# A change to a kernel

A Trainium2 kernel in raw Bass. Each change is traced through the code before it is run; then its result is given, and at the end why.

## The inputs

From the reference program:

~~~python
D_MODEL = 1024
BATCH = 1
SEQ = 1024
DEPTH = 1
DEC_BATCH = 8
DEC_SEQ = 8
PAST_LEN = 2048
PAGE_SIZE = 128
N_HEADS = 8
N_KV_HEADS = 2
REP = N_HEADS // N_KV_HEADS
HEAD_DIM = 64
ATTN_WIDTH = N_HEADS * HEAD_DIM
KV_WIDTH = N_KV_HEADS * HEAD_DIM
WINDOW = 128
ATTN_BLOCK = WINDOW
ROT_DIM = HEAD_DIM // 4
ROPE_THETA = 500000.0
NEG_INF = -1e30
SSM_WIDTH = D_MODEL - ATTN_WIDTH
SSM_GROUP = 16
N_SSM_GROUPS = SSM_WIDTH // SSM_GROUP
SSM_STATE = 64
IN_WIDTH = ATTN_WIDTH + 2 * KV_WIDTH + SSM_WIDTH
PEER_HEADS = 8
N_KEYS = 128
N_EXPERTS = N_KEYS * N_KEYS
PEER_TOPK = 16
PEER_QDIM = 256
PEER_HALF = PEER_QDIM // 2
PEER_CHUNK = 128
RMS_EPS = 1e-5
kernel_name = 'hymba_swa_s5_peer_step'
~~~

The reference program's inputs, by name, type and shape:

~~~text
x_prompt: float32 [1, 1024, 1024]
x_sample: float32 [8, 8, 1024]
cache_k: float32 [1, 8, 128, 2, 64]
cache_v: float32 [1, 8, 128, 2, 64]
state_ssm_re: float32 [1, 8, 32, 64]
state_ssm_im: float32 [1, 8, 32, 64]
norm_mix: float32 [1, 1024]
w_in: float32 [1, 1024, 1280]
b_in: float32 [1, 1280]
attn_sinks: float32 [1, 8]
ssm_lam_re: float32 [1, 32, 64]
ssm_lam_im: float32 [1, 32, 64]
ssm_log_step: float32 [1, 32]
ssm_b_re: float32 [1, 32, 64, 16]
ssm_b_im: float32 [1, 32, 64, 16]
ssm_c_re: float32 [1, 32, 16, 64]
ssm_c_im: float32 [1, 32, 16, 64]
ssm_d: float32 [1, 512]
ssm_w_glu: float32 [1, 512, 512]
ssm_b_glu: float32 [1, 512]
norm_attn_out: float32 [1, 512]
norm_ssm_out: float32 [1, 512]
w_out: float32 [1, 1024, 1024]
norm_ffn: float32 [1, 1024]
peer_w_query: float32 [1, 1024, 2048]
peer_sub_keys: float32 [1, 8, 2, 128, 128]
peer_u: float32 [1, 16384, 1024]
peer_v: float32 [1, 16384, 1024]
norm_final: float32 [1024]
~~~

## The kernel

This version passes the check below. Parts that the changes do not touch are left out, as marked.

~~~python
from contextlib import ExitStack
import concourse.bass as bass
import numpy as np
from concourse import mybir
F32 = mybir.dt.float32
U32 = mybir.dt.uint32
ALU = mybir.AluOpType
ACT = mybir.ActivationFunctionType
AX = mybir.AxisListType
P = 128
D = 1024
KD = D // P
SEQ, NB, DEC = 1024, 8, 8
NS_ROWS = NB * DEC
PT = SEQ // P
ROWS_PAD = (PT + 1) * P
assert 2 * NS_ROWS == P
PAST = 2048
HEADS, KV, REP, HD = 8, 2, 4, 64
AW = HEADS * HD
W = 128
ROT = HD // 4
HALF = ROT // 2
SW = D - AW
GRP, CH, ST = 32, 16, 64
assert PT % 2 == 0
# ... lines 27 to 30 left out
IN_W = AW + 2 * KV * HD + SW
U_COL = AW + 2 * KV * HD
EH, KEYS, TOPK, QH = 8, 128, 16, 128
EPS = 1e-5
NEG = float(np.float32(-1e30))
SCALE = HD ** -0.5
TWO_PI = 2 * np.pi
# ... lines 38 to 41 left out
class Count:
    def __init__(self, sem, step=1):
        self.sem, self.step = sem, step
        self.first = 2 if step == 1 else 1
    def prime(self, eng):
        assert self.step == 1
        eng.sem_inc(self.sem, 1)
    def mark(self, ins):
        ins.then_inc(self.sem, 16 if self.step >= 16 else 1)
    def of(self, eng, t):
        if isinstance(t, int) and t + self.first <= 0:
            return
        eng.wait_ge(self.sem, (t + self.first) * self.step)
    def held(self, eng, t):
        self.of(eng, t)
        eng.nop(nofuse=True)
class Steps:
    def __init__(self, sem):
        self.sem, self.n = sem, 0
    def mark(self, ins):
        self.n += 1
        ins.then_inc(self.sem, 1)
        return self.n
    def chain(self, eng, ins):
        self.mark(ins)
        eng.wait_ge(self.sem, self.n)
# ... lines 68 to 70 left out
    def sb(self, name, shape, dt=F32):
        return self.ctx.enter_context(self.nc.sbuf_tensor(name, shape, dt))
# ... lines 73 to 81 left out
def bcast(ap, n, dim):
    shape = list(ap.shape)
    return ap.unsqueeze(dim).to_broadcast(shape[:dim] + [n] + shape[dim:])
def mix_tokens(nc, sems, a, s, shared, par):
    with ExitStack() as ctx:
        c = Core(nc, ctx, sems)
        w_in = c.sb("w_in", [P, KD, IN_W])
        w_top, g_attn, ident, half = shared.w_top, shared.g_attn, shared.ident, shared.half
        b_in = c.sb("b_in", [P, IN_W])
        g_mix = c.sb("g_mix", [P, KD])
        sink = c.sb("sink", [P, HEADS])
# ... lines 93 to 96 left out
        xs = c.sb("xs", [P, D])
        xT = c.sb("xT", [P, KD, P])
        pj = c.sb("pj", [P, 2, IN_W])
        rt = c.sb("rt", [P, 4, HEADS + KV, HALF])
        qT = c.sb("qT", [P, REP, P])
        kT = c.sb("kT", [P, 2, P])
        vb = c.sb("vb", [P, 2, P])
# ... lines 104 to 121 stand in the diff
        zeroed = c.sem("zeroed_a")
        x_in = [c.sem("x_in_even"), c.sem("x_in_odd")]
        tables_in, xk_in = c.count("tables_in", 32), c.count("xk_in", 16)
# ... lines 125 to 133 stand in the diff
        def x_is_in(eng, t, p):
            eng.wait_ge(x_in[p], (t - p + 2) * 8)
        def steps(eng, step):
            step(0, 0, first=True)
            with eng.Fori(0, PT // 2 - 1) as i:
                step(i * 2 + 1, 1)
                step(i * 2 + 2, 0)
            step(PT - 1, 1, last=True)
        with nc.Block() as block:
            @block.sync
            def _(sp):
                def load_x(t, p):
                    k["xs_done"].held(sp, t - 2)
                    sp.dma_start(xt[:, p, :], a["x"][bass.ts(t, P), :]).then_inc(x_in[p], 16)
                def load_tables(t, p):
                    k["maxed"].held(sp, t - 2)
                    tables_in.held(sp, t - 1)
                    tables_in.mark(sp.dma_start(rope[:, p, :], a["rope"][bass.ts(t, P), :]))
                    tables_in.mark(sp.dma_start(mask[:, p, :], a["mask"][bass.ts(t, P), :]))
                def load_residual(t, p):
                    xk_in.held(sp, t - 1)
                    xk_in.mark(sp.dma_start(xk[:, p, :], a["x"][bass.ts(t, P), :]))
                def store_x1(t, p):
                    k["x1_done"].held(sp, t)
                    x1_out.mark(sp.dma_start(s["x1"][bass.ts(t, P), :], xk[:, p, :]))
                def store_u(t, p):
                    k["pj_done"].held(sp, t)
                    u_out.held(sp, t - 1)
                    u_out.mark(sp.dma_start(s["u"][bass.ts(t, P), :], pj[:, p, U_COL:]))
                def step(t, p, first=False, last=False):
# ... lines 164 to 166 left out
                    if not first:
                        store_x1(t - 1, 1 - p)
                        x1_out.held(sp, t - 1)
# ... lines 170 to 174 left out
                sp.dma_start(ident[:], a["ident"]).then_inc(weights, 16)
                sp.dma_start(g_mix[:], a["g_mix"]).then_inc(weights, 16)
                sp.dma_start(half[:], a["minus_half"]).then_inc(weights, 16)
                sp.dma_start(b_in[:], a["b_in"].to_broadcast([P, IN_W])).then_inc(weights, 16)
                w_rows = a["w_in"].rearrange("(k p) n -> p k n", p=P)
                for b in (2, 0, 1):
                    lo, hi = W_COLS[b]
                    sp.dma_start(w_in[:, :, lo:hi], w_rows[:, :, lo:hi]).then_inc(w_in_in[b], 16)
                    if b == 2:
                        par.load(sp, a)
# ... lines 185 to 191 stand in the diff
                sp.dma_start(shared.vc[:], a["cache_v"].rearrange("b j n -> j b n")).then_inc(shared.caches_in, 16)
                sp.dma_start(shared.mask_s[:], a["mask_s"]).then_inc(shared.caches_in, 16)
                sp.dma_start(shared.sink_s[:], a["sink_s"]).then_inc(shared.caches_in, 16)
                steps(sp, step)
                k["roped"].held(sp, PT)
                sp.dma_start(a["new_k_prompt"], pj[:, 1, AW:AW + KV * HD]).then_inc(kept, 16)
                sp.dma_start(a["new_v_prompt"], pj[:, 1, AW + KV * HD:U_COL]).then_inc(kept, 16)
                sp.dma_start(s["pj"], pj[0:NS_ROWS, 0, 0:U_COL]).then_inc(kept, 16)
                store_x1(PT - 1, 1)
                sp.wait_ge(kept, 16 * 3)
                x1_out.held(sp, PT - 1)
# ... lines 203 to 209 stand in the diff
                    mid.mark(pool.tensor_scalar(ms, src, 1.0 / width, EPS, ALU.mult, ALU.add))
                    mid.held(pool, t)
                    done.mark(pool.tensor_tensor(out, ms, half[:], ALU.pow))
                def rstd_x(t):
# ... lines 214 to 220 stand in the diff
                    cos = bcast(rope[:, p, 0:HALF], HEADS + KV, 1)
                    sin = bcast(rope[:, p, HALF:], HEADS + KV, 1)
                    tables_in.held(pool, t)
                    k["pj_done"].held(pool, t)
                    k["roped"].held(pool, t - 1)
                    pool.tensor_tensor(rt[:, 0], x1, cos, ALU.mult)
                    pool.tensor_tensor(rt[:, 1], x2, sin, ALU.mult)
                    pool.tensor_tensor(rt[:, 2], x2, cos, ALU.mult)
                    k["rope_mul"].mark(pool.tensor_tensor(rt[:, 3], x1, sin, ALU.mult))
                    k["rope_mul"].held(pool, t)
# ... lines 231 to 243 stand in the diff
                rstd_x(0)
                rstd_x(1)
                rotate(0, 0)
                steps(pool, step)
# ... lines 248 to 255 stand in the diff
                    k["msx_done"].of(act, t - 1)
                    k["ssx_done"].mark(nc.scalar.activation(xs[:], xt[:, p, :], ACT.Square, accum_out=ssx))
                def step(t, p, first=False, last=False):
# ... lines 259 to 267 stand in the diff
                    for h in range(HEADS):
                        nc.scalar.activation(pr[:, h, :], sc[:, h, :], ACT.Exp, bias=nm[:, h:h + 1],
                                             accum_out=rs[:, h:h + 1])
                    k["probs_done"].mark(nc.scalar.activation(es, sd, ACT.Exp))
                    if not last:
                        squares(t + 2, p)
                    k["p_turned"].of(act, t)
                    k["weighed"].of(act, t - 1)
                    nc.scalar.activation(ptr[:, 0:4, :].rearrange("p a n -> p (a n)"), SCf[:, 0:512], ACT.Copy)
                    k["ptr_act"].mark(nc.scalar.activation(
                        ptr[:, 4:8, :].rearrange("p a n -> p (a n)"), SCf[:, 512:1024], ACT.Copy))
                squares(0, 0)
# ... lines 280 to 289 stand in the diff
                    k["ssx_done"].of(dve, t)
                    x_is_in(dve, t, p)
                    k["xs_done"].mark(nc.vector.tensor_scalar(xs[:], xt[:, p, :], rsx, None, ALU.mult))
                def take_columns(t):
                    k["x_turned"].of(dve, t)
                    k["projected"].of(dve, t - 1)
                    for b in range(2):
                        ins = nc.vector.tensor_tensor(
                            xT[:, 4 * b:4 * b + 4, :], PJ[:, b, :].rearrange("p (k n) -> p k n", n=P),
                            bcast(g_mix[:, 4 * b:4 * b + 4], P, 2), ALU.mult)
                    k["xT_done"].mark(ins)
                def take_projection(t, p):
                    k["projected"].of(dve, t)
                    u_out.of(dve, t - 2)
                    k["v_kept"].of(dve, t - 2)
# ... lines 305 to 346 stand in the diff
                    for h in range(HEADS):
                        ins = nc.vector.tensor_tensor_reduce(
# ... lines 349 to 364 stand in the diff
                        par.input_matrices(nc, dve)
                    take_projection(t + 1, 1 - p)
                    k["p_turned"].of(dve, t)
                    k["weighed"].of(dve, t - 1)
                    nc.vector.tensor_copy(ptr[:, 8:12, :].rearrange("p a n -> p (a n)"), SCf[:, 1024:1536])
                    k["ptr_dve"].mark(nc.vector.tensor_copy(
                        ptr[:, 12:16, :].rearrange("p a n -> p (a n)"), SCf[:, 1536:2048]))
                dve.wait_ge(weights, 16 * N_W)
                normalise(0, 0)
                take_columns(0)
                par.on_vector(nc, dve)
# ... lines 376 to 388 stand in the diff
                    k["pj_done"].of(pe, t - 1)
                    for j in range(KD):
                        ins = nc.tensor.transpose(PJ[:, j // 4, (j % 4) * P:(j % 4 + 1) * P],
                                                  xs[:, j * P:(j + 1) * P], ident[:])
                    k["x_turned"].mark(ins)
                def project(t):
                    k["xT_done"].of(pe, t)
                    for b in (2, 0, 1):
                        lo, hi = W_COLS[b]
                        if isinstance(t, int) and t == 0:
                            pe.wait_ge(w_in_in[b], 16)
                        if b == 0:
                            k["x1_done"].of(pe, t - 2)
                        for j in range(KD):
# ... lines 403 to 413 stand in the diff
                        for j in range(AW // P):
                            ins = nc.tensor.matmul(PJ[:, b, :], aT[:, j, :], w_top[:, j, 512 * b:512 * b + 512],
                                                   start=(j == 0), stop=(j == AW // P - 1))
                    k["mixed"].mark(ins)
                def step(t, p, first=False, last=False):
                    k["roped"].of(pe, t)
                    k["ptr_act"].of(pe, t - 1)
                    k["ptr_dve"].of(pe, t - 1)
                    for r in range(REP):
                        nc.tensor.transpose(QK[:, r * P:(r + 1) * P], pj[:, p, r * P:(r + 1) * P], ident[:])
# ... lines 424 to 443 stand in the diff
                            n = 2 * h + w
                            ins = nc.tensor.transpose(SCf[:, n * P:(n + 1) * P], pr[:, h, w * W:(w + 1) * W], ident[:])
                    k["p_turned"].mark(ins)
# ... lines 447 to 465 stand in the diff
    def __init__(self, core, phase):
        self.core, self.phase, self.sems = core, phase, {}
    def __getitem__(self, name):
        if name not in self.sems:
            self.sems[name] = self.core.sem(f"{self.phase}_{name}")
        return self.sems[name]
def mix_samples(nc, sems, a, s, shared):
    with ExitStack() as ctx:
        c = Core(nc, ctx, sems)
        w_top, g_attn, ident, half = shared.w_top, shared.g_attn, shared.ident, shared.half
        R, NK = NS_ROWS, W + DEC
        qkv = c.sb("qkv_s", [R, U_COL])
        kc, vc, mask, sink = shared.kc, shared.vc, shared.mask_s, shared.sink_s
        xr = c.sb("xr_s", [R, D])
        vn = c.sb("vn", [DEC, NB, P])
        qT = c.sb("qT_s", [P, NB, REP, DEC])
        kT = c.sb("kT_s", [P, NB, NK])
        sc = c.sb("sc_s", [P, 4, NK])
        pr = c.sb("pr_s", [P, 4, NK])
        ptb = c.sb("ptb", [P, 4, P])
        ptn = c.sb("ptn", [DEC, 4, P])
        small = c.sb("small_s", [P, 8, 4])
        stat = c.sb("stat_s", [P, 4])
        oS = c.sb("o_s", [P, 4, HD])
        at = c.sb("at_s", [R, AW])
        at2 = c.sb("at2_s", [R, AW])
        aT = c.sb("aT_s", [P, AW // P, R])
        mx, nm, sd, es, rs, den, rden = (small[:, i, :] for i in range(7))
        ss, ms, rstd = (stat[0:R, i:i + 1] for i in range(3))
        TR = c.ps("TR", [P, 512])
        KB = c.ps("KB", [P, NB, P])
        SS = c.ps("SS", [P, KV, 512])
        PO = c.ps("PO", [P, 2, 512])
        ev = Once(c, "s")
        xr_in = c.sem("xr_in_s")
        vn_in, qkv_in, back_in, stores = c.sem("vn_in"), c.sem("qkv_in"), c.sem("back_in"), c.sem("stores_s")
        def back(eng, hf):
            eng.wait_ge(ev["o_out"], 16)
# ... lines 504 to 510 stand in the diff
            def _(sp):
                sp.dma_start(qkv[:], s["pj"]).then_inc(qkv_in, 16)
                sp.dma_start(vn[:], s["pj"][:, AW + KV * HD:U_COL].rearrange("(b i) n -> i b n", i=DEC)).then_inc(vn_in, 16)
                sp.dma_start(xr[:], a["x"][SEQ:SEQ + R, :]).then_inc(xr_in, 16)
                for n, lo in (("k", AW), ("v", AW + KV * HD)):
                    out = a[f"new_{n}_sample"]
                    sp.dma_start(out[:, 0:W - DEC, :], a[f"cache_{n}"][:, DEC:W, :]).then_inc(stores, 16)
                    sp.dma_start(out[:, W - DEC:W, :], s["pj"][:, lo:lo + KV * HD].rearrange("(b i) n -> b i n", i=DEC)).then_inc(stores, 16)
# ... lines 519 to 526 left out
            def _(pool):
                pool.wait_ge(ev["ss"], 1)
                pool.tensor_scalar(ms, ss, 1.0 / AW, EPS, ALU.mult, ALU.add).then_inc(ev["ms"], 1)
                pool.wait_ge(ev["ms"], 1)
                pool.tensor_tensor(rstd, ms, half[0:R, :], ALU.pow).then_inc(ev["rstd"], 1)
            @block.scalar
            def _(act):
                act.wait_ge(ev["q_turned"], 1)
                nc.scalar.activation(qT[:], TR[:, 0:REP * R].rearrange("p (r b i) -> p b r i", r=REP, i=DEC), ACT.Copy)
                nc.scalar.activation(kT[:, :, W:NK], TR[:, REP * R:5 * R].rearrange("p (b i) -> p b i", i=DEC),
                                     ACT.Copy).then_inc(ev["qT"], 1)
                act.wait_ge(ev["shifted"], 1)
                for n in range(4):
                    nc.scalar.activation(pr[:, n, :], sc[:, n, :], ACT.Exp, bias=nm[:, n:n + 1], accum_out=rs[:, n:n + 1])
                nc.scalar.activation(es, sd, ACT.Exp).then_inc(ev["probs"], 1)
                act.wait_ge(ev["p_turned"], 1)
                nc.scalar.activation(ptb[:].rearrange("p n m -> p (n m)"), KB[:, 0:4, :].rearrange("p n m -> p (n m)"),
                                     ACT.Copy).then_inc(ev["ptb"], 1)
                nc.scalar.activation(ptn[:].rearrange("p n m -> p (n m)"),
                                     KB[0:DEC, 4:8, :].rearrange("p n m -> p (n m)"), ACT.Copy).then_inc(ev["ptn"], 1)
                back(act, 1)
            @block.vector
            def _(dve):
# ... lines 550 to 552 left out
                dve.wait_ge(ev["scored"], 1)
                for g in range(KV):
                    for hf in range(2):
                        n = 2 * g + hf
                        ins = nc.vector.tensor_tensor_reduce(
                            sc[:, n, :], SS[:, g, hf * NK:(hf + 1) * NK], mask[:], SCALE, sink[:, g:g + 1],
                            ALU.add, ALU.max, mx[:, n:n + 1])
                ins.then_inc(ev["maxed"], 1)
                dve.wait_ge(ev["maxed"], 1)
                nc.vector.tensor_scalar(nm, mx, -1.0, None, ALU.mult)
                nc.vector.tensor_tensor(sd.rearrange("p (g f) -> p g f", g=KV), bcast(sink[:], 2, 2),
                                        mx.rearrange("p (g f) -> p g f", g=KV), ALU.subtract).then_inc(ev["shifted"], 1)
                dve.wait_ge(ev["probs"], 1)
                nc.vector.tensor_tensor(den, rs, es, ALU.add).then_inc(ev["den"], 1)
                dve.wait_ge(ev["den"], 1)
                nc.vector.reciprocal(rden, den).then_inc(ev["rden"], 1)
                dve.wait_ge(ev["rden"], 1)
                dve.wait_ge(ev["weighed"], 1)
                nc.vector.tensor_tensor(oS[:], PO[:, 0, 0:4 * HD].rearrange("p (n d) -> p n d", d=HD),
                                        bcast(rden, HD, 2), ALU.mult).then_inc(ev["o_done"], 1)
                dve.wait_ge(xr_in, 16)
                dve.wait_ge(back_in, 16 * NB * KV)
                nc.vector.tensor_tensor_reduce(at2[:], at[:], at[:], 1.0, 0.0, ALU.mult, ALU.add, ss).then_inc(ev["ss"], 1)
                dve.wait_ge(ev["ss"], 1)
                dve.wait_ge(ev["rstd"], 1)
                nc.vector.tensor_scalar(at2[:], at[:], rstd, None, ALU.mult).then_inc(ev["at2"], 1)
                dve.wait_ge(ev["a_turned"], 1)
                nc.vector.tensor_tensor(aT[:], TR[:, 0:4 * R].rearrange("p (k n) -> p k n", n=R), bcast(g_attn[:], R, 2),
                                        ALU.mult).then_inc(ev["aT"], 1)
                dve.wait_ge(ev["mixed"], 1)
                for b in range(2):
                    row = xr[:, 512 * b:512 * b + 512]
                    ins = nc.vector.tensor_tensor(row, PO[0:R, b, :], row, ALU.add)
                ins.then_inc(ev["x1"], 1)
            @block.tensor
            def _(pe):
                pe.wait_ge(qkv_in, 16)
                for r in range(5):
                    ins = nc.tensor.transpose(TR[:, r * R:(r + 1) * R], qkv[:, r * P:(r + 1) * P], ident[0:R, 0:R])
                ins.then_inc(ev["q_turned"], 1)
                pe.wait_ge(shared.caches_in, 16 * 4)
                for b in range(NB):
                    ins = nc.tensor.transpose(KB[:, b, :], kc[:, b, :], ident[:])
# ... lines 596 to 598 left out
                for g in range(KV):
                    for b in range(NB):
                        row = 32 * (b % 4)
                        ins = nc.tensor.matmul(SS[row:row + 32, g, (b // 4) * NK:(b // 4 + 1) * NK],
                                               qT[g * HD:(g + 1) * HD, b].rearrange("p r i -> p (r i)"),
                                               kT[g * HD:(g + 1) * HD, b, :], start=True, stop=True)
                ins.then_inc(ev["scored"], 1)
                pe.wait_ge(ev["probs"], 1)
                for n in range(4):
                    nc.tensor.transpose(KB[:, n, :], pr[:, n, 0:W], ident[:])
                for n in range(4):
                    ins = nc.tensor.transpose(KB[0:DEC, 4 + n, :], pr[:, n, W:NK], ident[:])
                ins.then_inc(ev["p_turned"], 1)
# ... lines 612 to 614 left out
                for b in range(NB):
                    for g in range(KV):
                        n, row = 2 * g + b // 4, 32 * (b % 4)
                        out = PO[row:row + 32, 0, n * HD:(n + 1) * HD]
                        nc.tensor.matmul(out, ptb[:, n, row:row + 32], vc[:, b, g * HD:(g + 1) * HD], start=True, stop=False)
                        ins = nc.tensor.matmul(out, ptn[:, n, row:row + 32], vn[:, b, g * HD:(g + 1) * HD],
                                               start=False, stop=True)
                ins.then_inc(ev["weighed"], 1)
                pe.wait_ge(ev["at2"], 1)
                for j in range(AW // P):
                    ins = nc.tensor.transpose(TR[:, j * R:(j + 1) * R], at2[:, j * P:(j + 1) * P], ident[0:R, 0:R])
                ins.then_inc(ev["a_turned"], 1)
                pe.wait_ge(ev["aT"], 1)
                for b in range(2):
                    for j in range(AW // P):
                        ins = nc.tensor.matmul(PO[0:R, b, :], aT[:, j, :], w_top[:, j, 512 * b:512 * b + 512],
                                               start=(j == 0), stop=(j == AW // P - 1))
                ins.then_inc(ev["mixed"], 1)
def mul(eng, st, dst, x, y, t1, t2, part):
    if part == 0:
        eng.tensor_tensor(t1, x[0], y[0], ALU.mult)
        st.chain(eng, eng.tensor_tensor(t2, x[1], y[1], ALU.mult))
        st.chain(eng, eng.tensor_tensor(dst, t1, t2, ALU.subtract))
        return
    eng.tensor_tensor(t1, x[0], y[1], ALU.mult)
    st.chain(eng, eng.tensor_tensor(t2, x[1], y[0], ALU.mult))
    st.chain(eng, eng.tensor_tensor(dst, t1, t2, ALU.add))
def reduce_angle(eng, st, r, k, x, quarter):
    st.chain(eng, eng.tensor_scalar(k, x, 1.0 / TWO_PI, 0.25 if quarter else 0.0, ALU.mult, ALU.add))
    st.chain(eng, eng.tensor_scalar(k, k, ROUND, None, ALU.add))
    st.chain(eng, eng.tensor_scalar(k, k, ROUND, None, ALU.subtract))
    st.chain(eng, eng.scalar_tensor_tensor(r, k, -PI_HI, x, ALU.mult, ALU.add))
    st.chain(eng, eng.scalar_tensor_tensor(r, k, -PI_LO, r, ALU.mult, ALU.add))
    if quarter:
        st.chain(eng, eng.tensor_scalar(r, r, float(np.float32(np.pi / 2)), None, ALU.add))
    st.chain(eng, eng.tensor_scalar(r, r, PI_MAX, -PI_MAX, ALU.min, ALU.max))
class SsmParameters:
    def __init__(self, c):
        self.WBt = [c.sb(f"WBt_{x}", [P, PAIRS, P]) for x in "ri"]
        self.WC = [c.sb(f"WC_{x}", [P, PAIRS, (L + 1) * CH]) for x in "ri"]
        self.T1, self.T2 = (c.sb(f"T{i}", [P, PAIRS * (L + 1) * CH]) for i in (1, 2))
# ... lines 656 to 663 left out
        self.v = {n: c.sb(f"v_{n}", [P, PAIRS]) for n in
                  "dt lrdt th mag mag8 k r1 r2 k2 sin cos den t t2 m1 zr zi ph k3 q1 q2 k4 us uc g1 g2".split()}
# ... lines 666 to 690 left out
    def on_vector(self, nc, dve):
# ... lines 692 to 696 left out
        def tell(eng, name):
            eng.sem_inc(ev[name], 1)
# ... lines 699 to 771 left out
        self.w_top = c.sb("w_top", [P, AW // P, D])
        self.g_attn = c.sb("g_attn", [P, AW // P])
        self.ident = c.sb("ident", [P, P])
        self.half = c.sb("minus_half", [P, 1])
def run_ssm(nc, sems, a, s, par):
    with ExitStack() as ctx:
        c = Core(nc, ctx, sems)
        ident = c.sb("ident_c", [P, P])
# ... lines 780 to 801 left out
        def tell(eng, name):
            eng.sem_inc(ev[name], 1)
        with nc.Block() as block:
            @block.sync
            def _(sp):
                sp.dma_start(ident[:], a["ident"]).then_inc(loads, 16)
# ... lines 808 to 885 left out
            def _(dve):
# ... lines 887 to 897 left out
                tt(K16[:, :, 0:CH], K16[:, :, 0:CH], dd[:], ALU.add).then_inc(ev["k16"], 1)
# ... lines 899 to 992 left out
class PerTile:
    def __init__(self, sem, per):
        self.sem, self.n, self.base, self.per = sem, 0, 0, per
    def chain(self, eng, t, ins, nop=False):
        self.n += 1
        ins.then_inc(self.sem, 1)
        eng.wait_ge(self.sem, self.n if t is None else self.base + t * self.per + self.n)
# ... lines 1000 to 1006 left out
def retrieve_experts(nc, sems, a, s):
    with ExitStack() as ctx:
        c = Core(nc, ctx, sems)
        KS, NSLOT, RING, DG, BATCH, LEAD = TOPK, EH * TOPK, 8, 4, 2, 3
# ... lines 1011 to 1030 left out
        ident = c.sb("ident_d", [P, P])
# ... lines 1032 to 1038 left out
        S = c.sb("S", [P, EH, KEYS])
# ... lines 1040 to 1060 left out
        stat = c.sb("stat_e", [P, 16])
# ... lines 1062 to 1085 left out
        def row_is_in(eng, t, s_):
            eng.wait_ge(uv_in[s_ % RING], t * (16 * NSLOT // RING) + 16 * (s_ // RING + 1))
# ... lines 1088 to 1096 left out
        with nc.Block() as block:
            @block.sync
            def _(sp):
# ... lines 1100 to 1118 left out
                sp.dma_start(ident[:], a["ident"]).then_inc(early, 16)
# ... lines 1120 to 1122 left out
                sp.dma_start(w_bot[:], a["w_out"][AW:D, :].rearrange("(k p) n -> p k n", p=P)).then_inc(bottom, 16)
# ... lines 1124 to 1160 left out
            def _(act):
# ... lines 1162 to 1164 left out
                def prepare(t, h, j):
                    at = (h, j)
# ... lines 1167 to 1209 left out
                def activate(t, s_):
                    cols = slice(s_, s_ + BATCH)
                    act.wait_ge(dots, t * NSLOT + s_ + BATCH)
                    A(act_w[:, cols], dot[:, cols], ACT.Gelu).then_inc(gelus, 1)
# ... lines 1214 to 1267 left out
            def _(dve):
# ... lines 1269 to 1287 left out
                def prepare(t, h, j):
                    at = (h, j)
# ... lines 1290 to 1364 left out
                def product(t, s_):
# ... lines 1366 to 1370 left out
                    V.tensor_tensor_reduce(row, row, xn[:, g, :], 1.0, 0.0, ALU.mult, ALU.add, dot[:, s_:s_ + 1]).then_inc(dots, 1)
# ... lines 1372 to 1403 left out
                for n in ("zb_done yn_done ynT_done xr_done xn_done topped_a topped_b idx_ready idx_rest nmax_done gate_ready gate_rest picked "
                          "acc_taken ss_o_done ms_y_done ms_x_done ms_o_done out_ready").split():
# ... lines 1406 to 1420 left out
                with dve.Fori(0, PT - 1) as t:
                    retrieve("steady", t)
                dch.turn_ends()
                retrieve("eighth", PT - 1)
                dch.turn_ends()
                retrieve("samples", PT)
            @block.tensor
            def _(pe):
                def prepare(t, h, j):
                    at = (h, j)
                    if at == (0, 4):
# ... lines 1432 to 1434 left out
                        for n in range(SW // P):
                            ins = nc.tensor.transpose(TQ[:, 0, n * P:(n + 1) * P], y[:, n * P:(n + 1) * P], ident[:])
                        k["y_turned"].mark(ins)
                    elif at == (0, 9):
# ... lines 1439 to 1444 left out
                    elif at == (1, 11):
# ... lines 1446 to 1448 left out
                        for n in range(SW // P):
                            ins = nc.tensor.transpose(TQ[:, 0, n * P:(n + 1) * P], y[:, n * P:(n + 1) * P], ident[:])
                        k["yn_turned"].mark(ins)
                    elif at in ((2, 1), (2, 3)):
                        b = int(at == (2, 3))
# ... lines 1454 to 1460 left out
                    elif at == (2, 15):
                        k["xn_done"].of(pe, t)
                        for n in range(KD):
                            ins = nc.tensor.transpose(TQ[:, n // 4, (n % 4) * P:(n % 4 + 1) * P],
                                                      xn_next[:, n * P:(n + 1) * P], ident[:])
# ... lines 1466 to 1479 left out
                    elif at in ((3, 13), (4, 10)):
# ... lines 1481 to 1488 left out
                    elif at == (7, 14):
# ... lines 1490 to 1501 left out
                def begin(t):
                    k["xr_done"].of(pe, t)
                    k["acc_taken"].of(pe, t - 1)
                    for b in range(2):
                        ins = nc.tensor.matmul(ACC[:, b, :], ident[:], xr[:, 512 * b:512 * b + 512],
# ... lines 1507 to 1529 left out
                for n in ("picks_spread xn_spread_a xn_spread_b y_turned z_done yn_turned bot_done xn_turned q_a q_b q_c q_d s_a s_b acc_begun").split():
# ... lines 1531 to 1544 left out
                with pe.Fori(0, PT - 1) as t:
                    retrieve("steady", t)
                retrieve("eighth", PT - 1)
                retrieve("samples", PT)
# ... lines 1549 to 1564 left out
def host_layout(x):
    f = {n: np.ascontiguousarray(np.asarray(v)) for n, v in x.items()}
    rows = np.zeros((ROWS_PAD, D), np.float32)
    rows[:SEQ] = f["x_prompt"].reshape(SEQ, D)
    rows[SEQ:SEQ + NS_ROWS] = f["x_sample"].reshape(NS_ROWS, D)
    pos = np.zeros(ROWS_PAD, np.float32)
    pos[:SEQ] = np.arange(SEQ)
    pos[SEQ:SEQ + NS_ROWS] = np.tile(PAST + np.arange(DEC), NB)
    inv = np.float32(500000.0) ** (-np.arange(HALF, dtype=np.float32) * np.float32(2.0) / np.float32(ROT))
    ang = pos[:, None] * inv[None, :].astype(np.float32)
    rope = np.concatenate([np.cos(ang), np.sin(ang)], axis=1).astype(np.float32)
    q, key = np.arange(P)[:, None], np.arange(W)[None, :]
    off = np.float32(NEG / SCALE)
    mask = np.zeros((ROWS_PAD, 2 * W), np.float32)
    for t in range(PT):
        own = np.where(key <= q, 0, off)
        before = np.where((key > q) & (t > 0), 0, off)
        mask[t * P:(t + 1) * P] = np.concatenate([own, before] if t % 2 == 0 else [before, own], axis=1)
    i, key = (np.arange(P) % DEC)[:, None], np.arange(W + DEC)[None, :]
    mask_s = np.where((key > i) & (key <= W + i), 0, off).astype(np.float32)
    def pairs(v):
        v = v.reshape(PAIRS, 2, ST, *v.shape[2:])
        return np.ascontiguousarray(np.moveaxis(v, 0, 2).reshape(2 * ST, PAIRS, *v.shape[3:]))
    cols = np.concatenate([np.arange(AW).reshape(KV, REP, HD).transpose(1, 0, 2).ravel(), np.arange(AW, IN_W)])
    out = {
        "x": rows, "rope": rope, "mask": mask, "mask_s": mask_s,
        "ident": np.eye(P, dtype=np.float32), "stack": np.tile(np.eye(P // 2, dtype=np.float32), (2, 1)),
        "spread": np.concatenate([np.tile(np.eye(P // 2, dtype=np.float32), (1, 2)) if r == g else np.zeros((P // 2, P), np.float32)
                                  for r in range(2) for g in range(2)]).reshape(2, 2, P // 2, P).transpose(0, 2, 1, 3).reshape(P, 2 * P),
# ... lines 1594 to 1600 stand in the diff
        "sink_s": np.ascontiguousarray(np.broadcast_to(
            f["attn_sinks"].reshape(KV, 1, REP, 1), (KV, 4, REP, DEC)).reshape(KV, P).T),
        "w_out": f["w_out"][0], "w_glu": f["ssm_w_glu"][0], "b_glu": f["ssm_b_glu"].reshape(1, SW),
        "cache_k": f["cache_k"].reshape(NB, W, KV * HD), "cache_v": f["cache_v"].reshape(NB, W, KV * HD),
        "h0_re": pairs(np.moveaxis(f["state_ssm_re"][0], 0, 2)), "h0_im": pairs(np.moveaxis(f["state_ssm_im"][0], 0, 2)),
        "lam_re": pairs(f["ssm_lam_re"][0]), "lam_im": pairs(f["ssm_lam_im"][0]),
        "log_step": pairs(np.broadcast_to(f["ssm_log_step"][0][:, None], (GRP, ST))),
        "b_re": pairs(f["ssm_b_re"][0]), "b_im": pairs(f["ssm_b_im"][0]),
        "c_re": pairs(np.swapaxes(f["ssm_c_re"][0], 1, 2)), "c_im": pairs(np.swapaxes(f["ssm_c_im"][0], 1, 2)),
        "d_skip": f["ssm_d"].reshape(1, SW),
        "w_query": f["peer_w_query"][0],
        "keys": np.ascontiguousarray(np.transpose(f["peer_sub_keys"][0], (3, 0, 1, 2)).reshape(QH, EH * 2 * KEYS)),
        "place": np.arange(62, dtype=np.float32).reshape(1, 62),
        "uv_table": np.concatenate([f["peer_u"][0], f["peer_v"][0]], axis=1),
    }
    return {n: np.ascontiguousarray(v) for n, v in out.items()}
OUTPUTS = {
    "y": (SEQ + NS_ROWS, D), "new_k_prompt": (W, KV * HD), "new_v_prompt": (W, KV * HD),
    "ssm_re_prompt": (P, PAIRS), "ssm_im_prompt": (P, PAIRS),
    "new_k_sample": (NB, W, KV * HD), "new_v_sample": (NB, W, KV * HD),
    "ssm_re_sample": (P, PAIRS, NB), "ssm_im_sample": (P, PAIRS, NB),
}
SCRATCH = {
    "u": (ROWS_PAD, SW), "x1": (ROWS_PAD, D), "pj": (NS_ROWS, U_COL),
    "attn_s": (P, 4 * HD), "y_ssm": (ROWS_PAD, SW),
}
def kernel(**inputs):
# ... lines 1628 to 1637 left out
    got = {n: np.asarray(r[f"out_{n}"]) for n in OUTPUTS}
    def groups(v):
        v = np.moveaxis(v.reshape(2, ST, PAIRS, *v.shape[2:]), 2, 0)
        return v.reshape(GRP, ST, *v.shape[3:])
    def state(n, sample):
        v = groups(got[n])
        return np.moveaxis(v, 2, 0)[None] if sample else v[None, None]
    window = (1, 1, W, KV, HD)
    windows = (1, NB, W, KV, HD)
    return (got["y"][:SEQ].reshape(1, SEQ, D), got["y"][SEQ:].reshape(NB, DEC, D),
            got["new_k_prompt"].reshape(window), got["new_v_prompt"].reshape(window),
            state("ssm_re_prompt", False), state("ssm_im_prompt", False),
            got["new_k_sample"].reshape(windows), got["new_v_sample"].reshape(windows),
            state("ssm_re_sample", True), state("ssm_im_sample", True))
~~~

## The check

Each version is built for the chip and then run in the instruction-level simulator with its race detector on. The run must end, and the outputs must be finite and agree with the reference within bounds. A version can fail by a data race, a semaphore race, a deadlock, NaN or inf, wrong values, a read of memory that it has not written, or a refusal by the build. The simulator fills memory that was never written with NaN and refuses most reads of bytes that still belong to an earlier tile. The race detector takes semaphore waits and drains, with what follows from them, as order. Queue order serves between TensorE's matmuls and transposes, except in the row-tile case below; on another engine it does not order a compute instruction's write after an earlier compute instruction's read, whatever the distance. It also counts as data races, when nothing orders them, two engines on one PSUM bank and 32-partition quadrant, reads included; two matmuls from different row tiles of one tiling mode into one bank and quadrant; and two Pool instructions in which different Q7 cores both read or both write the same 16 partitions, the cores being counted from each operand's start partition. A wait on an engine's compute instruction covers its earlier compute instructions. Most reads of SBUF or PSUM bytes last written under another tensor's name are refused, padding included.

## Change 1, to the kernel above

~~~diff
--- before.py
+++ after.py
@@ -104,18 +104,19 @@
         sc = c.sb("sc", [P, HEADS, 2 * W])
         pr = c.sb("pr", [P, HEADS, 2 * W])
         ptr = c.sb("ptr", [P, 2 * HEADS, P])
-        at = c.sb("at", [P, AW])
-        at2 = c.sb("at2", [P, AW])
-        aT = c.sb("aT", [P, AW // P, P])
+        sq = c.sb("sq", [P, REP, P])
+        aT = c.sb("aT", [P, REP, P])
+        ones = c.sb("ones", [P, 1])
         small = c.sb("small_a", [P, 8, HEADS])
         stat = c.sb("stat_a", [P, 8])
         mx, nm, sd, es, rs, den, rden = (small[:, i, :] for i in range(7))
-        ssx, msx, rsx, ssa, msa, rsa = (stat[:, i:i + 1] for i in range(6))
+        ssx, msx, rsx, msa, rsa = (stat[:, i:i + 1] for i in range(5))
         PJ = c.ps("PJ", [P, 3, 512])
         SC = c.ps("SC", [P, 4, 2, 2 * W])
         X = c.ps("X", [P, 512])
         QK = SC[:, 2:4, :, :].rearrange("p b c n -> p (b c n)")
         SCf = SC[:, :, :, :].rearrange("p b c n -> p (b c n)")
+        ptr_g = ptr[:].rearrange("p (g r w) n -> p g w r n", g=KV, w=2)
         weights, late = c.sem("weights_in"), c.sem("late_in")
         w_in_in = [c.sem(f"w_in_in{b}") for b in range(3)]
         kept = c.sem("kv_out")
@@ -125,9 +126,9 @@
         u_out = c.count("u_out", 16)
         x1_out = c.count("x1_out", 16)
         names = ("ssx_done rsx_done xs_done x_turned xT_done projected pj_done roped v_kept qk_turned "
-                 "qkT_done scored maxed shifted probs_done p_turned ptr_act ptr_dve weighed at_done "
-                 "ssa_done rsa_done at2_done a_turned aT_done mixed x1_done msx_done msa_done rope_mul "
-                 "den_done rden_done").split()
+                 "qkT_done scored maxed shifted probs_done p_turned ptr_act ptr_dve weighed "
+                 "sq_done summed rsa_done aT_done mixed x1_done msx_done msa_done rope_mul "
+                 "den_done rden_done normed").split()
         k = {n: c.count(n) for n in names}
         N_W = 4
         W_COLS = ((0, 512), (512, U_COL), (U_COL, IN_W))
@@ -185,7 +186,7 @@
                 load_tables(0, 0)
                 sp.dma_start(sink[:], a["sink"].to_broadcast([P, HEADS])).then_inc(late, 16)
                 sp.dma_start(g_attn[:], a["g_attn"]).then_inc(late, 16)
-                sp.dma_start(w_top[:], a["w_out"][0:AW, :].rearrange("(k p) n -> p k n", p=P)).then_inc(late, 16)
+                sp.dma_start(w_top[:], a["w_top"].rearrange("(k p) n -> p k n", p=P)).then_inc(late, 16)
                 load_residual(0, 0)
                 store_u(0, 0)
                 sp.dma_start(shared.kc[:], a["cache_k"].rearrange("b j n -> j b n")).then_inc(shared.caches_in, 16)
@@ -203,7 +204,7 @@
                 u_out.held(sp, PT)
             @block.gpsimd
             def _(pool):
-                for n in ("roped", "rsx_done", "msx_done", "v_kept", "rsa_done", "msa_done", "rope_mul"):
+                for n in ("roped", "rsx_done", "msx_done", "v_kept", "rsa_done", "rope_mul"):
                     k[n].prime(pool)
                 def rstd(t, src, ms, out, width, ready, mid, done):
                     ready.held(pool, t)
@@ -214,7 +215,9 @@
                     k["xs_done"].held(pool, t - 1)
                     rstd(t, ssx, msx, rsx, D, k["ssx_done"], k["msx_done"], k["rsx_done"])
                 def rstd_a(t):
-                    rstd(t, ssa, msa, rsa, AW, k["ssa_done"], k["msa_done"], k["rsa_done"])
+                    k["msa_done"].held(pool, t)
+                    k["x1_done"].held(pool, t - 1)
+                    k["rsa_done"].mark(pool.tensor_tensor(rsa, msa, half[:], ALU.pow))
                 def rotate(t, p):
                     heads = pj[:, p, 0:AW + KV * HD].rearrange("p (h d) -> p h d", d=HD)
                     x1, x2 = heads[:, :, 0:HALF], heads[:, :, HALF:ROT]
@@ -231,13 +234,14 @@
                     pool.tensor_tensor(x1, rt[:, 0], rt[:, 1], ALU.subtract)
                     k["roped"].mark(pool.tensor_tensor(x2, rt[:, 2], rt[:, 3], ALU.add))
                 def step(t, p, first=False, last=False):
+                    k["weighed"].held(pool, t - 1)
+                    k["v_kept"].mark(pool.tensor_copy(vb[:, p, :], pj[:, p, AW + KV * HD:U_COL]))
                     if not first:
                         rstd_a(t - 1)
-                    k["weighed"].held(pool, t - 1)
-                    k["v_kept"].mark(pool.tensor_copy(vb[:, p, :], pj[:, p, AW + KV * HD:U_COL]))
                     if not last:
                         rstd_x(t + 2)
                     rotate(t + 1, 1 - p)
+                pool.memset(ones[:], 1.0).then_inc(zeroed, 1)
                 pool.memset(kT[:, 1, :], 0.0).then_inc(zeroed, 1)
                 pool.memset(vb[:, 1, :], 0.0).then_inc(zeroed, 1)
                 pool.wait_ge(weights, 16 * N_W)
@@ -248,8 +252,12 @@
                 rstd_a(PT - 1)
             @block.scalar
             def _(act):
-                for n in ("ssx_done", "qkT_done", "probs_done", "ptr_act"):
+                for n in ("ssx_done", "qkT_done", "probs_done", "ptr_act", "sq_done"):
                     k[n].prime(act)
+                def square_attention(t):
+                    k["aT_done"].of(act, t)
+                    k["summed"].of(act, t - 1)
+                    k["sq_done"].mark(nc.scalar.activation(sq[:].rearrange("p r n -> p (r n)"), X[:], ACT.Square))
                 def squares(t, p):
                     x_is_in(act, t, p)
                     k["x_turned"].of(act, t - 1)
@@ -259,9 +267,11 @@
                     k["qk_turned"].of(act, t)
                     k["scored"].of(act, t - 1)
                     if first:
-                        act.wait_ge(zeroed, 2)
+                        act.wait_ge(zeroed, 3)
                     nc.scalar.activation(qT[:].rearrange("p r n -> p (r n)"), QK[:, 0:512], ACT.Copy)
                     k["qkT_done"].mark(nc.scalar.activation(kT[:, p, :], QK[:, 512:512 + P], ACT.Copy))
+                    if not first:
+                        square_attention(t - 1)
                     k["shifted"].of(act, t)
                     k["p_turned"].of(act, t - 1)
                     k["den_done"].of(act, t - 1)
@@ -280,10 +290,11 @@
                 squares(1, 1)
                 par.on_scalar(nc, act)
                 steps(act, step)
+                square_attention(PT - 1)
             @block.vector
             def _(dve):
-                for n in ("xs_done", "xT_done", "pj_done", "maxed", "shifted", "ptr_dve", "at_done", "ssa_done",
-                          "at2_done", "aT_done", "x1_done", "den_done", "rden_done"):
+                for n in ("xs_done", "xT_done", "pj_done", "maxed", "shifted", "ptr_dve", "msa_done",
+                          "aT_done", "x1_done", "den_done", "rden_done", "normed"):
                     k[n].prime(dve)
                 def normalise(t, p):
                     k["rsx_done"].of(dve, t)
@@ -305,42 +316,33 @@
                     for b, (lo, hi) in enumerate(W_COLS):
                         ins = nc.vector.tensor_tensor(pj[:, p, lo:hi], PJ[:, b, 0:hi - lo], b_in[:, lo:hi], ALU.add)
                     k["pj_done"].mark(ins)
-                def divide(t):
+                def take_attention(t):
                     k["weighed"].of(dve, t)
-                    k["rden_done"].of(dve, t)
-                    k["at2_done"].of(dve, t - 1)
-                    k["at_done"].mark(nc.vector.tensor_tensor(
-                        at[:].rearrange("p (h d) -> p h d", d=HD), X[:].rearrange("p (h d) -> p h d", d=HD),
-                        bcast(rden, HD, 2), ALU.mult))
-                    k["at_done"].of(dve, t)
-                    k["a_turned"].of(dve, t - 1)
-                    k["ssa_done"].mark(nc.vector.tensor_tensor_reduce(at2[:], at[:], at[:], 1.0, 0.0,
-                                                                      ALU.mult, ALU.add, ssa))
-                def normalise_out(t):
-                    k["ssa_done"].of(dve, t)
-                    k["rsa_done"].of(dve, t)
-                    k["at2_done"].mark(nc.vector.tensor_scalar(at2[:], at[:], rsa, None, ALU.mult))
-                def take_out_columns(t):
-                    k["a_turned"].of(dve, t)
                     k["mixed"].of(dve, t - 1)
                     k["aT_done"].mark(nc.vector.tensor_tensor(
-                        aT[:], X[:].rearrange("p (k n) -> p k n", n=P), bcast(g_attn[:], P, 2), ALU.mult))
+                        aT[:], X[:].rearrange("p (r n) -> p r n", n=P), bcast(g_attn[:], P, 2), ALU.mult))
+                def mean_square(t):
+                    k["summed"].of(dve, t)
+                    k["rsa_done"].of(dve, t - 1)
+                    k["msa_done"].mark(nc.vector.tensor_scalar(msa, X[:, 0:1], 1.0 / AW, EPS, ALU.mult, ALU.add))
+                def normalise_probs(t):
+                    k["rden_done"].of(dve, t)
+                    for h in range(HEADS):
+                        ins = nc.vector.tensor_scalar(pr[:, h, :], pr[:, h, :], rden[:, h:h + 1], None, ALU.mult)
+                    k["normed"].mark(ins)
                 def add_residual(t, p):
                     k["mixed"].of(dve, t)
+                    k["rsa_done"].of(dve, t)
                     xk_in.of(dve, t)
                     for b in range(2):
                         half_row = xk[:, p, 512 * b:512 * b + 512]
-                        ins = nc.vector.tensor_tensor(half_row, PJ[:, b, :], half_row, ALU.add)
+                        ins = nc.vector.scalar_tensor_tensor(half_row, PJ[:, b, :], rsa, half_row, ALU.mult, ALU.add)
                     k["x1_done"].mark(ins)
                 def step(t, p, first=False, last=False):
                     if not first:
-                        divide(t - 1)
+                        take_attention(t - 1)
                     normalise(t + 1, 1 - p)
-                    if not first:
-                        normalise_out(t - 1)
                     take_columns(t + 1)
-                    if not first:
-                        take_out_columns(t - 1)
                     k["scored"].of(dve, t)
                     k["probs_done"].of(dve, t - 1)
                     tables_in.held(dve, t)
@@ -349,16 +351,19 @@
                             sc[:, h, :], SC[:, h // 2, h % 2, :], mask[:, p, :], SCALE, sink[:, h:h + 1],
                             ALU.add, ALU.max, mx[:, h:h + 1])
                     k["maxed"].mark(ins)
+                    if not first:
+                        mean_square(t - 1)
                     k["maxed"].of(dve, t)
                     nc.vector.tensor_scalar(nm, mx, -1.0, None, ALU.mult)
                     k["shifted"].mark(nc.vector.tensor_tensor(sd, sink[:], mx, ALU.subtract))
                     if not first:
                         add_residual(t - 1, 1 - p)
                     k["probs_done"].of(dve, t)
-                    k["at_done"].of(dve, t - 1)
+                    k["normed"].of(dve, t - 1)
                     k["den_done"].mark(nc.vector.tensor_tensor(den, rs, es, ALU.add))
                     k["den_done"].of(dve, t)
                     k["rden_done"].mark(nc.vector.reciprocal(rden, den))
+                    normalise_probs(t)
                     if first:
                         par.output_matrices(nc, dve)
                     if last:
@@ -376,13 +381,12 @@
                 take_projection(0, 0)
                 dve.wait_ge(late, 16 * 3)
                 steps(dve, step)
-                divide(PT - 1)
-                normalise_out(PT - 1)
-                take_out_columns(PT - 1)
+                take_attention(PT - 1)
+                mean_square(PT - 1)
                 add_residual(PT - 1, 1)
             @block.tensor
             def _(pe):
-                for n in ("x_turned", "projected", "qk_turned", "scored", "p_turned", "weighed", "a_turned", "mixed"):
+                for n in ("x_turned", "projected", "qk_turned", "scored", "p_turned", "weighed", "summed", "mixed"):
                     k[n].prime(pe)
                 def turn_x(t):
                     k["xs_done"].of(pe, t)
@@ -403,11 +407,12 @@
                             ins = nc.tensor.matmul(PJ[:, b, 0:hi - lo], xT[:, j, :], w_in[:, j, lo:hi],
                                                    start=(j == 0), stop=(j == KD - 1))
                     k["projected"].mark(ins)
-                def turn_out(t):
-                    k["at2_done"].of(pe, t)
-                    for j in range(AW // P):
-                        ins = nc.tensor.transpose(X[:, j * P:(j + 1) * P], at2[:, j * P:(j + 1) * P], ident[:])
-                    k["a_turned"].mark(ins)
+                def sum_squares(t):
+                    k["sq_done"].of(pe, t)
+                    k["aT_done"].of(pe, t)
+                    for r in range(REP):
+                        ins = nc.tensor.matmul(X[:, 0:1], sq[:, r, :], ones[:], start=(r == 0), stop=(r == REP - 1))
+                    k["summed"].mark(ins)
                 def mix(t):
                     k["aT_done"].of(pe, t)
                     for b in range(2):
@@ -424,20 +429,19 @@
                     k["qk_turned"].mark(nc.tensor.transpose(
                         QK[:, 512:512 + P], pj[:, p, AW:AW + KV * HD], ident[:]))
                     turn_x(t + 1)
-                    if not first:
-                        turn_out(t - 1)
                     k["qkT_done"].of(pe, t)
-                    for h in range(HEADS):
+                    for h in (g * REP + r for r in range(REP) for g in range(KV)):
                         g, r = divmod(h, REP)
                         ins = nc.tensor.matmul(SC[:, h // 2, h % 2, :], qT[g * HD:(g + 1) * HD, r, :],
                                                kT[g * HD:(g + 1) * HD, :, :].rearrange("p a n -> p (a n)"),
                                                start=True, stop=True)
                     k["scored"].mark(ins)
                     if not first:
+                        sum_squares(t - 1)
                         k["xT_done"].of(pe, t + 1)
                         mix(t - 1)
                     project(t + 1)
-                    k["probs_done"].of(pe, t)
+                    k["normed"].of(pe, t)
                     k["maxed"].of(pe, t)
                     for h in range(HEADS):
                         for w in range(2):
@@ -447,19 +451,18 @@
                     k["ptr_act"].of(pe, t)
                     k["ptr_dve"].of(pe, t)
                     k["v_kept"].of(pe, t)
-                    k["aT_done"].of(pe, t - 1)
-                    for h in range(HEADS):
-                        g = h // REP
-                        for w in range(2):
-                            ins = nc.tensor.matmul(X[:, h * HD:(h + 1) * HD], ptr[:, 2 * h + w, :],
-                                                   vb[:, w, g * HD:(g + 1) * HD], start=(w == 0), stop=(w == 1))
+                    k["msa_done"].of(pe, t - 1)
+                    for w in range(2):
+                        for g in range(KV):
+                            ins = nc.tensor.matmul(X[g * HD:(g + 1) * HD, :], vb[:, w, g * HD:(g + 1) * HD], ptr_g[:, g, w],
+                                                   start=(w == 0), stop=(w == 1))
                     k["weighed"].mark(ins)
                 pe.wait_ge(weights, 16 * N_W)
                 turn_x(0)
                 project(0)
                 pe.wait_ge(late, 16 * 3)
                 steps(pe, step)
-                turn_out(PT - 1)
+                sum_squares(PT - 1)
                 k["pj_done"].of(pe, PT)
                 mix(PT - 1)
 class Once:
@@ -504,7 +507,7 @@
             for b in range(4 * hf, 4 * hf + 4):
                 for g in range(KV):
                     src = s["attn_s"][32 * (b % 4):32 * (b % 4) + 32, (2 * g + hf) * HD:(2 * g + hf + 1) * HD]
-                    eng.dma_start(at[b * DEC:(b + 1) * DEC, g * 256:(g + 1) * 256].rearrange("i (r d) -> i r d", d=HD),
+                    eng.dma_start(at[b * DEC:(b + 1) * DEC, :].rearrange("i (r g d) -> i g r d", g=KV, d=HD)[:, g],
                                   src.rearrange("(r i) d -> i r d", i=DEC)).then_inc(back_in, 16)
         with nc.Block() as block:
             @block.sync
@@ -1594,7 +1597,8 @@
         "minus_half": np.full((P, 1), -0.5, np.float32),
         "w_in": f["w_in"][0][:, cols], "b_in": f["b_in"].reshape(1, IN_W)[:, cols],
         "g_mix": np.ascontiguousarray(f["norm_mix"].reshape(KD, P).T),
-        "g_attn": np.ascontiguousarray(f["norm_attn_out"].reshape(AW // P, P).T),
+        "g_attn": np.ascontiguousarray(f["norm_attn_out"].reshape(AW)[cols[:AW]].reshape(AW // P, P).T),
+        "w_top": f["w_out"][0][cols[:AW]],
         "g_ssm": np.ascontiguousarray(f["norm_ssm_out"].reshape(SW // P, P).T),
         "g_ffn": f["norm_ffn"].reshape(1, D), "g_final": f["norm_final"].reshape(1, D),
         "sink": f["attn_sinks"].reshape(1, HEADS),
~~~

### Trace

1. The hunks, in order.
 - Buffers: `at`, `at2` go; `sq` [P,4,128], `ones` [P,1] and the view `ptr_g` come; `ssa` goes.
 - Names: `at_done ssa_done at2_done a_turned` go; `sq_done summed normed` come.
 - SP: `w_top` loads from `a["w_top"]`.
 - Pool: `rstd_a` keeps only the power; `v_kept` moves ahead; `ones` memset added; `msa_done` no longer primed here.
 - ACT: `square_attention`, `zeroed` 3, final call.
 - DVE: `take_attention`, `mean_square`, `normalise_probs`, residual with `rsa`.
 - PE: `sum_squares` into `X[:, 0:1]`, new score order, wait on `normed`, transposed weighing in `X`.
 - Samples: `back` permutes `at` columns. Host: `g_attn`, `w_top` permuted.

2. Do the layouts agree? `ptr` slot is 2h+w with h=4g+r, so "(g r w)" fits; `ptr_g[:, 1, 0]` takes slots 8,10,12,14, heads 4..7 own half. The product `vb[:, w, g*64:...]` (K=128, M=64) by 4x128 columns lands in `X[g*64+d, r*128+n]`. `cols[:AW]` at index r*128+g*64+d is g*256+r*64+d, so row block j=r of `w_top` and column r of `g_attn` match `aT[:, r, :]`. AW//P = 4 = REP, so `mix` keeps its trip count.

3. Is the norm the same? `pr` is scaled by `rden` before transposing, so X holds normalised attention. ACT squares X before `g_attn`; four matmuls against `ones` sum 128 partitions each, 512 dims, giving tokens on partitions. msa = sum/512+EPS, rsa its power -0.5. `scalar_tensor_tensor(half_row, PJ, rsa, half_row, mult, add)` scales per token, and the scale commutes with the column contraction. Values agree.

4. Samples share `w_top` and `g_attn`. The destination "i (r g d) -> i g r d" at g puts head (g,r) at column r*128+g*64, the same permutation; shapes are [8,4,64] both sides. The partition is still dim 0. The squared sum does not care about column order.

5. Who writes `ones` before PE reads? Pool memset, `zeroed`+1. ACT in its first step waits `zeroed` 3, which needs all three memsets. `sq_done(0)` comes later on ACT, and `sum_squares(0)` waits on it. Ordered by transitivity. `X` is full before ACT reads it: both 64-partition halves, all 512 columns.

6. Bank X, one trip for t=3. PE step 3 waits `msa_done(2)` (value 4), writes X, marks `weighed` to 5. DVE step 4 `take_attention(3)` waits 5, reads X, marks `aT_done` 5. ACT `square_attention(3)` waits that, so DVE and ACT never share the bank; marks `sq_done` 5. PE `sum_squares(3)` waits both, writes column 0. DVE `mean_square(3)` waits `summed` 5, then `msa_done` 5 frees PE. No engine pair overlaps on X.

7. Written bits in X: w=0 for g=0 clears quadrants 0,1; w=0 for g=1 clears quadrants 2,3; w=1 then adds to each. The Trainium skill's PSUM page makes the cleared region the bank times the quadrants written, so these interleaved groups are independent. `sum_squares` opens with start at r=0, clearing old bits before its own sums.

8. Does the new score order let row tiles meet? Order of h is 0,4,1,5,2,6,3,7. g=0 uses rows 0-63 and banks 0,0,1,1; g=1 uses rows 64-127 and banks 2,2,3,3. Neighbours at different row tiles go to banks 0/2 or 1/3, never one bank. QK banks 2,3 are released by `qkT_done(t)`, waited before. Closed.

9. `aT`: `take_attention(t)` waits `mixed(t-1)`, and mixed covers the last PE reads. `sq`: ACT waits `summed(t-1)`. `msa`: DVE waits `rsa_done(t-1)`, Pool's read done. `rsa`: Pool waits `x1_done(t-1)`; DVE reads after `rsa_done(t)`.

10. `pr`: DVE scales after `probs_done(t)` and `rden_done(t)`; PE waits `normed(t)`; next exps wait `p_turned(t)`. `rden` and `den`: `normed(t-1)` is waited before `den` is rewritten, covering both the reciprocal and the scaling. `rs` is held by `den_done(t-1)`, `mx` by `probs_done(t-1)`, which follows `shifted(t-1)`.

11. Removed waits: `v_kept` no longer follows `rstd_a`, but `pj_done(t)` was held in `rotate(t)` and `weighed(t-1)` stays in front. PE lost `aT_done(t-1)` before weighing; `sum_squares(t-1)` waited it already.

12. Deadlock, step t middle. DVE: take, normalise(t+1), columns(t+1), scored(t), mean_square(t-1), mixed(t-1)+rsa(t-1), probs(t), projected(t+1). PE: qk, turn_x(t+1), scored(t), sum_squares(t-1), xT_done(t+1), mix, project (bank 0 after `x1_done(t-1)`), normed(t), weigh. ACT: copies, square(t-1), shifted(t). `summed(t-1)` needs ACT's square, which needs `aT_done(t-1)`, DVE's first act. `rsa(t-1)` needs Pool, whose preceding work is v_kept(t) and rotate(t), both satisfied by step t-1. `x1_done(t-1)` needs only `mixed`, earlier on PE. `rstd_x(t+2)` is later on Pool and needs ACT's squares(t+2), after x_turned(t+1). No cycle.

13. Ends. t=0: `msa_done(-1)` waits 1, primed by DVE; `mixed(-1)`, `summed(-1)`, `rsa_done(-1)` each wait 1, each primed once by its marking engine, and `msa_done` lost its Pool prime as DVE gained it. Last: DVE takes 7, ACT squares 7, PE sums, DVE means, Pool powers, PE `pj_done(8)` then mix, DVE adds. Every count reaches 9.

14. Legality. The residual op has one PSUM tensor; `pow` on Pool stays in SBUF; `X[64:128]` output is column tile 64; the moving operand is 512 elements in two free dims. Whether the builder accepts a 3-D moving operand against a 2-D output, the Trainium skill does not say; nothing printed refuses it. SBUF shrinks by about 2 KiB per partition. Lines 1628-1637 on declaring inputs are left out.

15. The riskiest new access is `sum_squares` overwriting X column 0 while DVE and ACT read X; `k["sq_done"].of(pe, t)` with `aT_done` closes it, and `msa_done(t-1)` closes the reuse. The forecast is a pass, with small doubt on the operand shape.

Verdict before the run: it passes the check (chance of passing: 87 in 100).

### Result

The version passed the check. It also gave the right result on a Trainium2 chip.

## Why change 1 passed

A near version failed with a data race:

~~~text
PsumBankConflict: PSUM bank conflict (core 0): DVE READ(X) and the earlier Activation READ(X) both use PSUM bank 7, partitions 0-31, and nothing orders them: the earlier instruction is Activation instruction #24 and engine DVE is only synchronized with Activation instructions through #23.
Prior Instruction I-507 : ACT Activation wait:S[summed]>=R[Activation_tmp_504] out=[dt.float32@sq_set:[[512, 128], [1, 512]]] in=[dt.float32@X_set:[[512, 128], [1, 512]], 0, 1, 0] func=ActivationFunctionType.Square  update:S[sq_done]++1
[cut]
~~~

From that version to this one:

~~~diff
--- before.py
+++ after.py
@@ -256,5 +256,5 @@
                     k[n].prime(act)
                 def square_attention(t):
-                    k["weighed"].of(act, t)
+                    k["aT_done"].of(act, t)
                     k["summed"].of(act, t - 1)
                     k["sq_done"].mark(nc.scalar.activation(sq[:].rearrange("p r n -> p (r n)"), X[:], ACT.Square))
@@ -265,6 +265,4 @@
                     k["ssx_done"].mark(nc.scalar.activation(xs[:], xt[:, p, :], ACT.Square, accum_out=ssx))
                 def step(t, p, first=False, last=False):
-                    if not first:
-                        square_attention(t - 1)
                     k["qk_turned"].of(act, t)
                     k["scored"].of(act, t - 1)
@@ -273,4 +271,6 @@
                     nc.scalar.activation(qT[:].rearrange("p r n -> p (r n)"), QK[:, 0:512], ACT.Copy)
                     k["qkT_done"].mark(nc.scalar.activation(kT[:, p, :], QK[:, 512:512 + P], ACT.Copy))
+                    if not first:
+                        square_attention(t - 1)
                     k["shifted"].of(act, t)
                     k["p_turned"].of(act, t - 1)
@@ -344,6 +344,4 @@
                     normalise(t + 1, 1 - p)
                     take_columns(t + 1)
-                    if not first:
-                        mean_square(t - 1)
                     k["scored"].of(dve, t)
                     k["probs_done"].of(dve, t - 1)
@@ -354,4 +352,6 @@
                             ALU.add, ALU.max, mx[:, h:h + 1])
                     k["maxed"].mark(ins)
+                    if not first:
+                        mean_square(t - 1)
                     k["maxed"].of(dve, t)
                     nc.vector.tensor_scalar(nm, mx, -1.0, None, ALU.mult)
@@ -430,6 +430,4 @@
                         QK[:, 512:512 + P], pj[:, p, AW:AW + KV * HD], ident[:]))
                     turn_x(t + 1)
-                    if not first:
-                        sum_squares(t - 1)
                     k["qkT_done"].of(pe, t)
                     for h in (g * REP + r for r in range(REP) for g in range(KV)):
@@ -440,4 +438,5 @@
                     k["scored"].mark(ins)
                     if not first:
+                        sum_squares(t - 1)
                         k["xT_done"].of(pe, t + 1)
                         mix(t - 1)
~~~

The fragile place is bank 7, `X`, right after the weighing. Two engines read it whole: `take_attention` on DVE and `square_attention` on ACT. The message calls two such reads with nothing between them a bank conflict; the Trainium skill's PSUM page likewise counts ScalarE and VectorE reads of one bank and quadrant as a collision.

In the near version ACT waited on `k["weighed"].of(act, t)`, the same event that releases DVE's `take_attention`, so both reads could start together. Its message shows that: the earlier access is the ACT `Square` reading all 512 columns, and DVE is synchronized only through ACT instruction #23, while the Square is #24. The DVE reader is not printed; it is likely `take_attention`, because `mean_square` waits on `summed`, which PE marks only after `sq_done`.

The passing version has `k["aT_done"].of(act, t)`, so DVE's read is complete before ACT's begins. Then `k["sq_done"].of(pe, t)` holds PE's write of column 0, `k["summed"].of(dve, t)` holds `mean_square`, and `k["msa_done"].of(pe, t - 1)` holds the next weighing. Every hand-over of the bank carries a wait. The other moves in the near diff do not order these two reads. The near version on a chip: not run.

The trace in hindsight. The forecast was right. Step 6 decided it: `weighed`, `aT_done`, `sq_done`, `summed` and `msa_done` pass bank `X` along one chain.

Step 2, "heads 4..7 own half": slot w=0 is the tile's own half only for even t, since `kT[:, p, :]`, `vb[:, p, :]` and the mask swap the halves on odd tiles; the slot numbers stand.
Step 8, "go to banks 0/2 or 1/3": the banks in issue order are 0,2,0,2,1,3,1,3, so h=5 in bank 2 also neighbours h=2 in bank 1; they still differ.
Step 12, "needs only `mixed`": `add_residual` also waits on `rsa_done` and `xk_in`.
Step 13, "Every count reaches 9": `pj_done` covers tiles 0 to 8 and reaches 10, the value `pj_done(8)` waits for.

The result settles step 14's doubt about the moving operand with two free dimensions against a 2-D output. The input declarations noted there as left out carried no part of the reasoning.

To carry over. When a change makes a second engine read a PSUM bank that another engine already reads after the same producer, check that one reader waits on the other's completion, not just on the producer; two reads of one bank and quadrant count as a conflict.
